# A change to a kernel

A Trainium2 kernel in raw Bass. Each change is traced through the code before it is run; then its result is given, and at the end why.

## The inputs

From the reference program:

~~~python
D_MODEL = 1024
BATCH = 1
SEQ = 256
DEPTH = 2
HEAD_DIM = 64
HEADS_A = 8
HEADS_B = 8
HEADS_C = 8
WIDTH = HEADS_A * HEAD_DIM
N_BRANCH = 3
ROPE_DIM = HEAD_DIM // 4
ROPE_THETA = 500000.0
MOBA_BLOCK = 256
MOBA_TOPK = 3
MOBA_Q_CHUNK = 32
IDX_HEADS = 8
IDX_DIM = 64
DSA_TOPK_MAX = 256
Q_BLOCK = 128
RMS_EPS = 1e-6
SECTION_SIZES = (
    WIDTH, WIDTH, WIDTH, WIDTH,
    WIDTH, WIDTH, WIDTH, WIDTH,
    WIDTH, WIDTH, WIDTH, WIDTH,
    IDX_HEADS * IDX_DIM, IDX_DIM, IDX_HEADS,
    HEADS_C,
    N_BRANCH * D_MODEL,
)
D_IN = sum(SECTION_SIZES)
SPLIT_POINTS = tuple(int(v) for v in np.cumsum(SECTION_SIZES)[:-1])
GRID_W = 64
CTX_LEN = 256
N_FOURIER_GROUPS = 4
FOURIER_GROUP_DIM = D_MODEL // 8
FOURIER_WIDTH = N_FOURIER_GROUPS * FOURIER_GROUP_DIM
N_SGU_HEADS = 4
SGU_HEAD_DIM = D_MODEL // 8
SGU_WIDTH = N_SGU_HEADS * SGU_HEAD_DIM
CHUNK = 128
EVEN_IN_WIDTH = FOURIER_WIDTH + 2 * SGU_WIDTH
EVEN_OUT_WIDTH = FOURIER_WIDTH + SGU_WIDTH
NA_HEADS = 16
def setup_inputs(seed=0):
    out = dict(first_inputs(seed))
    for name, value in second_inputs(seed + 1).items():
        if name != "x":
            out[name + "_2"] = value
    return out
def setup_inputs(seed=0):
    import zlib
    import numpy as np
    out = dict(_drawn_inputs(seed))
    spreads = {}
    factors = {'norm_gain': 3.842,
     'even_b_s_2': 3.418,
     'odd_q_g_2': 8.0,
     'odd_k_g_2': 8.0,
     'odd_rpb_2': 38.052,
     'ffn_conv_b_2': 8.0}
    for name, (base, spread) in spreads.items():
        noise = np.random.default_rng([zlib.crc32(name.encode()), seed]).standard_normal(out[name].shape)
        drawn = base * np.exp(spread * noise) if base else spread * noise
        out[name] = __import__('jax').numpy.asarray(drawn.astype(out[name].dtype))
    for name, factor in factors.items():
        out[name] = (out[name] * factor).astype(out[name].dtype)
    return out
~~~

## The kernel

This version passes the check below. Parts that the changes do not touch are left out, as marked.

~~~python
from contextlib import ExitStack
import numpy as np
import concourse.bass as bass
from concourse import mybir
F32 = mybir.dt.float32
F32R = mybir.dt.float32r
ALU = mybir.AluOpType
ACT = mybir.ActivationFunctionType
AX = mybir.AxisListType
P = 128
D = 1024
KC = D // P
SEQ = 256
# ... lines 14 to 21 left out
D_FF = 2816
FC = D_FF // P
# ... lines 24 to 104 left out
    def step(self, *names):
        self.count[self.part] += 1
        for name in names:
            self.names[(self.part, name)] = self.count[self.part]
        return 1
# ... lines 110 to 114 left out
        per = self.total("layer")
# ... lines 116 to 127 left out
    def at(self, name, before=False):
        if before and self.part == "layer":
            return self.layer * self.total("layer") + (self.total("start") + self.known.get(("layer", name), 0))
        for part in (self.part, "layer", "start"):
            if (part, name) in self.known and not (before and part == "end"):
                return self.value(part, self.known[(part, name)])
        assert not self.known, name
        return 1
# ... lines 136 to 224 left out
def end_order():
# ... lines 226 to 237 left out
    def norm(tag, s):
# ... lines 239 to 356 left out
END_JOBS = {}
# ... lines 358 to 372 left out
def program(nc, ins, out, known):
    with ExitStack() as ctx:
        at = [DMA_SCRATCH]
        def sb(name, shape, dt=F32, offset=None):
            size = 4 * int(np.prod(shape[1:]))
            if offset is None:
                offset = at[0]
                at[0] += (size + 31) // 32 * 32
            return nc.alloc_sbuf_tensor_at(name, shape, dt, offset=offset)
# ... lines 382 to 390 left out
        ones = sb("ones", [P, P])
# ... lines 392 to 461 left out
        at[0] = base
# ... lines 463 to 474 left out
        f_hi = sb("f_hi", [P, FC // 2, 512], F32R)
        f_lo_at = at[0]
        f_lo = sb("f_lo", [P, FC // 2, 512], F32R)
# ... lines 478 to 481 left out
        f_t = sb("f_t", [P, 4, 512], offset=h2_at)
        dft_f = [sb(f"dft_f{n}", [P, 4, 256], offset=h2_at + 8192 + 4096 * n) for n in range(2)]
        v_sq = sb("v_sq", [P, 4, 512], offset=f_lo_at + 8192)
        gated_b = sb("gated_b", [P, 2, 512], offset=root_at)
        u_t = sb("u_t", [P, 4, 512], offset=area)
        v_s = sb("v_s", [P, 4, 512], offset=area + 8192)
        v_sum = sb("v_sum", [P, 16], offset=area + 16384)
        v_inv = sb("v_inv", [P, 16], offset=area + 16448)
        tail = 8 * 2048
# ... lines 491 to 497 stand in the diff
        q_n = sb("q_n", [P, KC, SEQ], offset=f_hi_at + 8192)
        head_sum = sb("head_sum", [P, KC, 32], offset=f_hi_at + 16384)
        head_spread = sb("head_spread", [P, 2, P], offset=f_hi_at + 17408)
        qk_sq = sb("qk_sq", [P, 4, 512], offset=f_lo_at + 8192)
        window = sb("window", [P, SEQ], offset=f_lo_at + 16384)
        near_max = sb("near_max", [P, 2, 2], offset=f_lo_at + 18432)
        near_sum = sb("near_sum", [P, 2, 2], offset=f_lo_at + 18464)
        near_inv = sb("near_inv", [P, 4, 2], offset=f_lo_at + 18496)
        near_o = sb("near_o", [P, 2, P], offset=f_lo_at + 18560)
        near_ib = sb("near_ib", [P, 2, P], offset=f_lo_at + 19584)
        near_p = [sb(f"near_p{n}", [P, 2, 512], offset=h2_hi_at + 4096 * n) for n in range(3)]
        near_pt = sb("near_pt", [P, 2, 4, 2, P], offset=h2_hi_at + 12288)
        bias = [sb(f"bias{n}", [P, 4, SEQ], offset=c_t_at + 4096 * n if n < 2 else h2_hi_at + 20480)
# ... lines 511 to 528 left out
        bank_t = bank("bank_t", [P, 4, P])
        bank_o = bank("bank_o", [P, 512])
        bank_m = bank("bank_m", [P, 512])
        pe_steps, act_steps, dve_steps, pool_steps = (sem(f"{n}_steps") for n in ("pe", "act", "dve", "pool"))
# ... lines 533 to 540 left out
        end_loaded = sem("end_loaded")
# ... lines 542 to 547 left out
        pe_, act_, dve_, pool_ = (Steps(known.get(n)) for n in ("pe", "act", "dve", "pool"))
# ... lines 549 to 555 left out
            return 1 if kind_or_n in ("nq", "wo", "up1", "down1") else 2
        end_value, so_far = [], [16 * DEPTH * len(UNITS) // SLOTS] * SLOTS
        for u, (kind, i) in enumerate(END_UNITS):
            so_far[u % SLOTS] += 32 if kind in ("up0", "up1") else 16
            end_value.append(so_far[u % SLOTS])
        def size(kind):
            return FC // 2 * P if kind in ("down0", "down1") else UNIT
        x_streams = (x_t, c_t)
# ... lines 564 to 570 stand in the diff
            flat = [bank_s[:, 2 * t_:2 * t_ + 2, :].rearrange("p a b -> p (a b)") for t_ in range(2)]
            flat += [bank_o[:, :], bank_t[:, :, :].rearrange("p a b -> p (a b)")]
            c0, c1 = FINISH[n]
            return bank_m[:, t * P:t * P + P] if n == 2 else flat[2 * n + t][:, 0:(c1 - c0) * P]
        def backwards(t):
            dims = [list(d) for d in t.ap]
            n = dims[-1][1]
            return bass.AP(t.tensor, t.offset + n - 1, dims[:-1] + [[-1, n]])
# ... lines 579 to 581 left out
        def spread_bank(c):
            return [bank_s[:, 0:2, :].rearrange("p a k -> p (a k)"), bank_s[:, 2:4, :].rearrange("p a k -> p (a k)"),
                    bank_t[:, :, :].rearrange("p a b -> p (a b)"), bank_o][c % 4]
# ... lines 585 to 595 left out
        def _(sp):
            enter("start")
            def ada_columns(ly, n):
                return ins["ada_w"][ly].rearrange("(c p) n -> p c n", p=P)[:, :, n * 256:n * 256 + 256]
            sp.dma_start(ident[:, :], ins["ident"]).then_inc(x_loaded, 16)
            sp.dma_start(vec_in, ins["vectors"].rearrange("(a p) f -> p a f", p=P)).then_inc(x_loaded, 16)
            sp.dma_start(x_in, ins["x"][0].rearrange("(t p) f -> p t f", p=P)).then_inc(x_loaded, 16)
            for layer in range(DEPTH):
                enter("layer", layer)
                w_in_l = ins["w_in"][layer:layer + 1].rearrange("l (c p) n -> (l p) c n", p=P)
                def columns(c0, n):
                    return w_in_l[:, :, c0:c0 + n]
                for u, (kind, i) in enumerate(UNITS):
                    before = (u - SLOTS) % len(UNITS)
                    sp.wait_ge(pe_steps, pe_.at(f"unit{before}", before=u < SLOTS))
                    sp.sem_inc(sp_passed, 1)
                    slot = raw[:, u % SLOTS, :]
                    if kind == "branch":
                        n, half = divmod(i, 2)
                        src = ins["w_branch"][layer:layer + 1, n].rearrange("l (c p) n -> (l p) c n", p=P)[
                            :, :, half * 512:half * 512 + 512]
                        dst = slot.rearrange("p (c n) -> p c n", c=4)
                    else:
                        dst = slot.rearrange("p (c n) -> p c n", c=KC)
                        if kind == "out":
                            src = ins["w_out"][layer:layer + 1].rearrange("l (c p) n -> (l p) c n", p=P)[
# ... lines 622 to 626 left out
                        else:
                            section = "abc".index(kind[1]) * 4 + "qkvg".index(kind[0])
                            src = columns(section * WIDTH + i * 256, 256)
                    sp.dma_start(dst, src).then_inc(raw_loaded[u % SLOTS], 16)
                    if u == 41 and layer == DEPTH - 1:
                        sp.dma_start(c_in[:, :, :], ins["ctx"][0].rearrange("(t p) f -> p t f", p=P)
                                     ).then_inc(ctx_loaded, 16)
# ... lines 634 to 641 stand in the diff
                    for n, slot_n in enumerate(ADA_AT):
                        if u == min(slot_n + 2, len(UNITS) - 1):
                            sp.wait_ge(pe_steps, pe_.at(f"ada{(n - 1) % PACK}", before=n == 0))
                            sp.sem_inc(sp_passed, 1)
                            sp.dma_start(ada_raw[:, :].rearrange("p (c n) -> p c n", c=KC),
                                         ada_columns(*divmod(layer * PACK + n, MOD_UNITS))).then_inc(ada_loaded, 16)
            enter("end")
            for u, (kind, i) in enumerate(END_UNITS):
                if u >= SLOTS:
                    sp.wait_ge(pe_steps, pe_.at(f"unit{u - SLOTS}"))
                else:
                    sp.wait_ge(pe_steps, pe_.at(f"unit{len(UNITS) + u - SLOTS}", before=True))
                if u in LATE_LOAD:
                    t = LATE_LOAD[u]
                    n = LATE.index(t)
                    if n == 0:
                        sp.wait_ge(pe_steps, pe_.at(f"ada{PACK - 1}", before=True))
                    elif n == 1:
                        sp.wait_ge(dve_steps, dve_.at(f"h2 lo011 {KC - 1}"))
                    else:
                        sp.wait_ge(dve_steps, dve_.at(f"late ada{t - 2}"))
                    sp.dma_start(late_raw[n % 2][:, :].rearrange("p (c n) -> p c n", c=KC), ada_columns(1, t)
# ... lines 664 to 666 left out
                if kind in ("up0", "up1"):
                    src = ins["w_up"][int(kind[2])].rearrange("(c p) (g n) -> p c g n", p=P, g=2)
                    for gv in range(2):
                        sp.dma_start(slot.rearrange("p (c g n) -> p c g n", c=KC, g=2)[:, :, gv, :],
                                     src[:, :, gv, i * P:i * P + P]).then_inc(raw_loaded[u % SLOTS], 16)
                    continue
                if kind in ("down0", "down1"):
                    grp, m = divmod(i, KC)
                    rows = slice(grp * (D_FF // 2), (grp + 1) * (D_FF // 2))
                    src = ins["w_down"][int(kind[4]), rows, m * P:m * P + P].rearrange("(c p) n -> p c n", p=P)
                    dst = slot[:, 0:FC // 2 * P].rearrange("p (c n) -> p c n", c=FC // 2)
                else:
# ... lines 679 to 682 left out
                    src = ins[name].rearrange("(c p) n -> p c n", p=P)[:, :, c0 + i * 256:c0 + i * 256 + 256]
                sp.dma_start(dst, src).then_inc(raw_loaded[u % SLOTS], 16)
            for n, (c0, c1) in enumerate(FINISH):
                cols = slice(c0 * P, c1 * P)
                sp.wait_ge(act_steps, act_.at(f"out{n}"))
                sp.dma_start(out.rearrange("o (t p) f -> p (o t) f", p=P)[:, :, cols], out_sb[:, :, cols]
                             ).then_inc(stored, 16)
            sp.wait_ge(stored, 16 * len(FINISH))
        @block.tensor
        def _(pe):
# ... lines 693 to 714 left out
            for layer in range(DEPTH):
# ... lines 716 to 719 left out
                for what, *arg in ORDER:
                    if what == "unit":
# ... lines 722 to 734 left out
                        for j in range(2 if kind == "branch" else 1):
# ... lines 736 to 746 left out
                            if u == 0 or (kind, i) == ("out", 0):
                                ov = gb[:, :].rearrange("p (m t) -> p m t", m=2)
                                for c in range(KC):
                                    if u == 0:
                                        pe.wait_ge(x_gained, layer * KC + (c + 1))
                                    elif c % 2 == 0:
                                        pe.wait_ge(dve_steps, dve_.at(f"merged lo{c // 2}"))
# ... lines 754 to 990 left out
            def up_second():
                u = END_U[("up0", 1)]
                wh, wl = halves(u)
                k0, k1 = (END_JOBS[("up0", 1, j)] for j in range(2))
# ... lines 995 to 1026 left out
            for what, *arg in END:
# ... lines 1028 to 1109 left out
                elif what == "unit":
# ... lines 1111 to 1127 left out
                    pe.wait_ge(dve_steps, dve_.at(f"lo{u}"))
# ... lines 1129 to 1185 left out
                elif what == "ctx":
                    pe.wait_ge(ctx_loaded, 16)
                    pe.wait_ge(act_steps, act_.at(f"ctx h{KC - 1}"))
                    for b in range(4):
                        dst = [bank_s[:, 0:2, :], bank_s[:, 2:4, :], bank_o[:, :].rearrange("p (j t) -> p j t", j=2),
                               bank_t[:, :, :].rearrange("p (j t) n -> p j (t n)", j=2)][b]
# ... lines 1192 to 1196 left out
                elif what == "norm sum":
                    if tuple(arg) not in SUMS_INSIDE.values() and arg != ["01", 1]:
                        norm_sum(*arg)
                elif what == "norm spread":
                    if arg != ["01", 1]:
                        norm_spread(*arg)
                elif what == "sgu weights":
                    pe.wait_ge(end_loaded, 16 * END_LOADS)
                    pe.wait_ge(act_steps, act_.at("ctx3"))
                    for g_ in range(4):
                        last = nc.tensor.transpose(bank_t[:, g_, :], w_s[:, g_, :], ident[:, :])
                    last.then_inc(pe_steps, pe_.step("sgu weights"))
                elif what == "dft feature":
                    g_, = arg
                    pe.wait_ge(act_steps, act_.at("dft feature" + str(g_ - 1) if g_ else f"empty{END_JOBS[('f', 1, 1)]}"))
                    for t in range(4):
                        last = nc.tensor.matmul(bank_s[:, t, :], f_t[:, g_, t * P:t * P + P], dft_c[:, :],
                                                start=True, stop=True)
                    last.then_inc(pe_steps, pe_.step(f"dft feature{g_}"))
                elif what == "dft time":
# ... lines 1217 to 1239 stand in the diff
                    last.then_inc(pe_steps, pe_.step(f"sgu{g_}"))
                elif what == "qk sum":
                    x, half = arg
                    src = qk_sq[:, :, :].rearrange("p a (b t) -> p (a b) t", b=2) if x == "q" else qk_sq
                    nt = SEQ if x == "q" else 512
                    pe.wait_ge(odd_loaded, 16 * 3)
                    pe.wait_ge(act_steps, act_.at(f"squares{x}{half}"))
# ... lines 1247 to 1264 left out
                elif what == "near turn":
                    b, = arg
                    pe.wait_ge(act_steps, act_.at(f"near exp{b}"))
                    for hf in range(2):
                        if b:
                            pe.wait_ge(act_steps, act_.at(f"near turned{b - 1} {hf}"))
                        for kt in range(2):
                            for e in range(2):
                                dst = bank_t[:, 2 * kt + e, :] if hf == 0 else lanes(bank_m)[:, 2 * kt + e, :]
# ... lines 1274 to 1276 left out
                elif what == "near values":
# ... lines 1278 to 1282 left out
                    ob = bank_o if b % 2 == 0 else bank_g[0]
# ... lines 1284 to 1297 left out
        def _(act):
            enter("start")
            act.sem_inc(act_steps, act_.total("layer") or 1)
            act.dma_start(rope[:, :, :], ins["rope"]).then_inc(consts_loaded, 16)
            act.dma_start(causal[:, :, :], ins["causal"]).then_inc(consts_loaded, 16)
            act.dma_start(upto[:, :, :], ins["upto"]).then_inc(consts_loaded, 16)
            act.dma_start(pick[:, :], ins["pick"]).then_inc(consts_loaded, 16)
            act.dma_start(add_parts[:, :], ins["add_parts"]).then_inc(consts_loaded, 16)
# ... lines 1306 to 1317 left out
            for b in range(4):
                act.wait_ge(pe_steps, pe_.at(f"x turned{b}"))
                for j in range(2):
                    c = 2 * b + j
                    n = ROWS["norm_gain"] + c
                    nc.scalar.activation(o_hi[:, c, :], x_banks[b][:, j, :], ACT.Copy, scale=vec[:, n:n + 1]
                                         ).then_inc(act_steps, act_.step(f"x hi{c}"))
                if b % 2 == 0:
                    act.wait_ge(raw_loaded[b // 2], 16)
                    nc.scalar.activation(w_hi[:, b // 2, :], raw[:, b // 2, :], ACT.Copy
                                         ).then_inc(act_steps, act_.step(f"hi{b // 2}"))
# ... lines 1329 to 1340 left out
            for layer in range(DEPTH):
                enter("layer", layer)
                act_.again()
                def high(u):
# ... lines 1345 to 1349 left out
                    nc.scalar.activation(w_hi[:, u % SLOTS, :], raw[:, u % SLOTS, :], ACT.Copy
                                         ).then_inc(act_steps, act_.step(f"hi{u}"))
                u = 0
                for what, *arg in ORDER:
                    if what == "unit":
# ... lines 1355 to 1357 left out
                        for j in range(2 if kind == "branch" else 1):
# ... lines 1359 to 1392 left out
                            else:
                                nc.scalar.activation(dst, gb, ACT.Copy).then_inc(act_steps, act_.step(f"empty{k}"))
# ... lines 1395 to 1426 left out
                    elif what == "ctx prep" and layer == DEPTH - 1:
# ... lines 1428 to 1434 left out
                        elif i == 1:
                            act.wait_ge(ctx_ready, 2)
                            nc.scalar.activation(token_root[:, 2:4], token_root[:, 2:4], ACT.Sqrt, scale=1.0 / D,
                                                 bias=eps[:, 0:1]).then_inc(ctx_ready, 1)
# ... lines 1439 to 1485 left out
                    elif what == "scores":
# ... lines 1487 to 1496 left out
                        else:
                            act.wait_ge(dve_steps, dve_.at(f"negmax{k}"))
                            for s in range(4):
                                last = nc.scalar.activation(pb[:, s, 0:nk], pb[:, s, 0:nk], ACT.Exp,
                                                            bias=negmax[:, k % 2, s:s + 1],
# ... lines 1502 to 1542 left out
            def hidden_high(ly, i):
# ... lines 1544 to 1547 left out
                nc.scalar.activation(f_hi[:, i % (FC // 2), 0:n], hidden[:, i % 2, 0:n], ACT.Copy
                                     ).then_inc(act_steps, act_.step(f"f hi{ly} {i}"))
            for what, *arg in END:
# ... lines 1551 to 1565 left out
                elif what == "final root":
                    act.wait_ge(pe_steps, pe_.at("final sums"))
                    nc.scalar.activation(token_root[:, 0:2], bank_o[:, SUM_COL:SUM_COL + 2], ACT.Sqrt, scale=1.0 / D,
                                         bias=eps[:, 0:1]).then_inc(act_steps, act_.step("final root"))
                elif what == "second root":
                    act.wait_ge(dve_steps, dve_.at("r1 squared y"))
                    nc.scalar.activation(token_root[:, 0:2], token_r[:, 1, 0:2], ACT.Sqrt, scale=1.0 / D,
                                         bias=eps[:, 0:1]).then_inc(act_steps, act_.step("second root"))
                elif what == "x norm":
                    c, = arg
                    act.wait_ge(dve_steps, dve_.at(f"x norm{c}"))
                    nc.scalar.activation(h2_hi[:, c, 0:SEQ], h2[:, c, 0:SEQ], ACT.Identity,
                                         bias=mod[:, 0, mod_col(0) + c, 0:1]).then_inc(act_steps, act_.step(f"x hi2 {c}"))
# ... lines 1579 to 1656 left out
                elif what == "norm sum":
# ... lines 1658 to 1664 left out
                    nc.scalar.activation(token_root[:, two], bank_m[:, two], ACT.Sqrt, scale=1.0 / D,
                                         bias=eps[:, 0:1]).then_inc(act_steps, act_.step(f"root{tag}{s_}"))
                elif what == "norm spread":
# ... lines 1668 to 1671 left out
                    nc.scalar.activation(m_rstd[:, s_ * SEQ:s_ * SEQ + SEQ].rearrange("p (a t) -> p a t", a=2),
                                         bank_t[:, 2 * s_:2 * s_ + 2, :], ACT.Copy
                                         ).then_inc(act_steps, act_.step(f"rstd{tag}{s_}"))
                elif what == "chunk":
# ... lines 1676 to 1678 left out
                    if by_pool(tag, s_, c):
                        act.wait_ge(pool_steps, pool_.at(f"normed{tag}{s_} {c}"))
                        nc.scalar.activation(h2[:, c, t], h2[:, c, t], ACT.Identity, scale=m_gain[:, c, s_:s_ + 1],
                                             bias=shift).then_inc(act_steps, act_.step(f"h2{tag}{s_} {c}"))
                        act.wait_ge(act_steps, act_.last())
                        nc.scalar.activation(h2_hi[:, c, t], h2[:, c, t], ACT.Copy
                                             ).then_inc(act_steps, act_.step(f"h2 hi{tag}{s_} {c}"))
                    else:
                        act.wait_ge(dve_steps, dve_.at(f"normed{tag}{s_} {c}"))
                        nc.scalar.activation(h2_hi[:, c, t], h2[:, c, t], ACT.Identity, bias=shift
                                             ).then_inc(act_steps, act_.step(f"h2 hi{tag}{s_} {c}"))
                elif what == "sgu weights":
                    act.wait_ge(pe_steps, pe_.at("sgu weights"))
                    nc.scalar.activation(w_s_t[:, :, :], bank_t[:, :, :], ACT.Copy
                                         ).then_inc(act_steps, act_.step("sgu weights"))
                elif what == "dft feature":
                    g_, = arg
                    act.wait_ge(pe_steps, pe_.at(f"dft feature{g_}"))
                    nc.scalar.activation(dft_f[g_ % 2][:, :, :], bank_s[:, :, :], ACT.Copy
# ... lines 1698 to 1712 stand in the diff
                elif what == "qk squares":
                    x, half = arg
                    if (x, half) == ("q", 0):
                        act.wait_ge(dve_steps, dve_.at("h2 lo101 7"))
                        act.dma_start(head_sum[:, :, :], ins["head_sum"]).then_inc(odd_loaded, 16)
                        act.dma_start(head_spread[:, :, :], ins["head_spread"]).then_inc(odd_loaded, 16)
                        act.dma_start(window[:, :], ins["window"]).then_inc(odd_loaded, 16)
# ... lines 1720 to 1729 left out
                elif what == "qk sum":
                    x, half = arg
                    if half:
# ... lines 1733 to 1735 left out
                        nc.scalar.activation(m_root[:, 0:nt], bank_m[:, 0:nt], ACT.Sqrt, scale=by,
                                             bias=e_[:, 0:1]).then_inc(act_steps, act_.step(f"root{x}"))
                elif what == "near exp":
# ... lines 1739 to 1748 left out
                    for e in range(2):
                        nc.scalar.activation(near_p[b % 3][:, e, :], near_banks(b)[:, e, :], ACT.Exp,
                                             bias=near_max[:, b % 2, e:e + 1], accum_out=near_sum[:, b % 2, e:e + 1]
                                             ).then_inc(act_steps, act_.step(f"near exp{b}"))
                elif what == "near turn":
                    b, = arg
                    for hf in range(2):
                        act.wait_ge(pe_steps, pe_.at(f"near turn{b} {hf}"))
                        src = bank_t[:, :, :] if hf == 0 else bank_m[:, :].rearrange("p (a b) -> p a b", a=4)
                        nc.scalar.activation(near_pt[:, b % 2, 2 * hf:2 * hf + 2, :, :].rearrange(
                            "p k e q -> p (k e) q"), src, ACT.Copy).then_inc(act_steps,
                                                                             act_.step(f"near turned{b} {hf}"))
                elif what == "near values":
                    b, = arg
                    act.wait_ge(pe_steps, pe_.at(f"near values{b}"))
                    ob = bank_o if b % 2 == 0 else bank_g[0]
                    nc.scalar.activation(near_ib[:, b % 2, :], ob[:, P:2 * P], ACT.Copy
                                         ).then_inc(act_steps, act_.step(f"near ib{b}"))
                elif what == "near split":
# ... lines 1768 to 1770 left out
                    nc.scalar.activation(
                        f_hi[:, 0:4, :].rearrange("p a (b t) -> p (a b) t", b=2)[:, c, qt * P:qt * P + P],
                        near_o[:, b % 2, :], ACT.Copy).then_inc(act_steps, act_.step(f"near hi{b}"))
                elif what == "finish":
# ... lines 1775 to 1777 left out
                    if n == 2:
                        act.wait_ge(pe_steps, pe_.at("finish2 1"))
                        nc.scalar.activation(out_sb[:, :, cols], bank_m[:, 0:2 * P].rearrange("p (t f) -> p t f", t=2),
                                             ACT.Copy).then_inc(act_steps, act_.step("out2"))
# ... lines 1782 to 1787 left out
        def _(pool):
# ... lines 1789 to 1792 left out
            nc.gpsimd.memset(ones[:, :], 1.0).then_inc(pool_steps, pool_.step("ones"))
# ... lines 1794 to 1796 left out
            for layer in range(DEPTH):
# ... lines 1798 to 1800 left out
                for what, *arg in ORDER:
                    if what == "ada" and arg[0] % PACK:
                        i, = arg
                        pool.wait_ge(act_steps, act_.at(f"ada row{i}"))
                        if i % PACK > 1:
                            pool.wait_ge(pool_steps, pool_.at(f"ada sum{i - 1}"))
                        nc.gpsimd.tensor_tensor(ada_sum[:, :], ada_sum[:, :], ada_row[:, :], ALU.add
                                                ).then_inc(pool_steps, pool_.step(f"ada sum{i}"))
# ... lines 1809 to 1841 left out
        def _(dve):
# ... lines 1843 to 1846 left out
            def add_squares(i, n):
# ... lines 1848 to 1850 left out
                nc.vector.tensor_tensor(to, to, qk[0][:, 2 * i:2 * i + 2, :], ALU.add).then_inc(x_squared, 1)
            def x_low(c, gains):
                dve.wait_ge(act_steps, act_.at(f"x hi{c}"))
# ... lines 1854 to 1856 left out
            def first_low(u):
                dve.wait_ge(act_steps, act_.at(f"hi{u}"))
                nc.vector.tensor_tensor(w_lo[:, u % SLOTS, :], raw[:, u % SLOTS, :],
                                        w_hi[:, u % SLOTS, :].bitcast(F32), ALU.subtract).then_inc(first_lo, 1)
# ... lines 1861 to 1863 left out
            for b in range(4):
                dve.wait_ge(act_steps, act_.at(f"x hi{2 * b + 1}"))
# ... lines 1866 to 2198 left out
            for what, *arg in END:
                if what in ("ahead", "ahead lo"):
                    low(END_U[tuple(arg)])
                elif what == "late ada":
# ... lines 2203 to 2208 left out
                    for s_ in range(2 if t < 8 else 1):
# ... lines 2210 to 2212 left out
                        for c in range(1, KC):
                            own()
                            nc.vector.scalar_tensor_tensor(to[:, :], w[:, c, :], s_keep[:, s_, c:c + 1], to[:, :],
                                                           ALU.mult, ALU.add).then_inc(
                                dve_steps, dve_.step(f"late{t}", f"late ada{t}"))
                elif what == "late mod":
# ... lines 2219 to 2222 left out
                    k0, k1 = late_col(c0 // 2, 0), late_col(t0, 1)
                    dve.wait_ge(pe_steps, pe_.at(f"late sums{n}"))
                    nc.vector.tensor_tensor(mod[:, 1, c0:c1, 0], bank_s[:, 2, k0:k0 + c1 - c0], vec[:, b0 + c0:b0 + c1],
                                            ALU.add).then_inc(dve_steps, dve_.step(f"late mod{n}"))
                    if n:
                        continue
                    nc.vector.tensor_tensor(mod[:, 1, c0:16, 1], bank_s[:, 2, k1:k1 + 16 - c0], vec[:, b0 + c0:b0 + 16],
                                            ALU.add).then_inc(dve_steps, dve_.step("late mod0"))
                    gain_all("10")
                elif what == "part" and arg[0] != "vs":
# ... lines 2233 to 2236 left out
                    for m in range(2 if kind == "eo" else 1):
# ... lines 2238 to 2240 left out
                        nc.vector.scalar_tensor_tensor(xs, bank_g[k % BANKS][:, m * SEQ:m * SEQ + SEQ], gate, xs,
                                                       ALU.mult, ALU.add).then_inc(dve_steps, dve_.step(f"empty{k}"))
                elif what == "ctx split":
# ... lines 2244 to 2246 left out
                    cs, t = slice(2 * b, 2 * b + 2), slice(SEQ, 2 * SEQ)
                    dve.wait_ge(act_steps, act_.at(f"ctx h{2 * b + 1}"))
                    nc.vector.tensor_copy(h2_hi[:, cs, t], h2[:, cs, t]).then_inc(dve_steps, dve_.step(f"ctx hi{b}"))
# ... lines 2250 to 2252 left out
                elif what == "final root":
# ... lines 2254 to 2259 left out
                    nc.vector.tensor_tensor(token_r[:, 1, 0:2], bank_o[:, SUM_COL + 2:SUM_COL + 4], token_r[:, 1, 0:2],
                                            ALU.mult).then_inc(dve_steps, dve_.step("r1 squared y"))
# ... lines 2262 to 2267 left out
                elif what == "x norm":
# ... lines 2269 to 2271 left out
                    nc.vector.scalar_tensor_tensor(h2[:, c, 0:SEQ], x_t[:, c, :], fg_gain[:, c:c + 1],
                                                   bank_m[:, SEQ:2 * SEQ], ALU.mult, ALU.mult
                                                   ).then_inc(dve_steps, dve_.step(f"x norm{c}"))
                elif what == "x split":
                    c, = arg
                    dve.wait_ge(act_steps, act_.at(f"x hi2 {c}"))
                    nc.vector.scalar_tensor_tensor(h2_lo[:, c, 0:SEQ], h2[:, c, 0:SEQ],
                                                   mod[:, 0, mod_col(0) + c, 0:1], h2_hi[:, c, 0:SEQ].bitcast(F32),
                                                   ALU.add, ALU.subtract).then_inc(dve_steps, dve_.step(f"x split{c}"))
                elif what == "x prime":
                    own()
                    for c in range(KC):
                        n = ROWS["final_gain"] + c
                        nc.vector.scalar_tensor_tensor(x_t[:, c, :], x_t[:, c, :], vec[:, n:n + 1], bank_m[:, 0:SEQ],
                                                       ALU.mult, ALU.mult).then_inc(dve_steps, dve_.step("x prime"))
                elif what == "unit":
# ... lines 2288 to 2299 left out
                    if up:
# ... lines 2301 to 2304 left out
                        for tap, to, of in ((0, slice(1, SEQ), slice(0, SEQ - 1)), (2, slice(0, SEQ - 1), slice(1, SEQ))):
                            own()
                            nc.vector.scalar_tensor_tensor(cv[:, :, to], gb[:, :, of], conv_col(ly, tap, i),
                                                           cv[:, :, to], ALU.mult, ALU.add).then_inc(
# ... lines 2309 to 2313 left out
                    for j in range(end_jobs(kind, i)):
# ... lines 2315 to 2329 left out
                        for m, s_, src in todo:
                            xs = x_streams[s_][:, m, :]
                            nc.vector.scalar_tensor_tensor(xs, src, mod[:, ly, part + m, s_:s_ + 1], xs,
                                                           ALU.mult, ALU.add).then_inc(dve_steps,
# ... lines 2334 to 2338 left out
                elif what == "sums":
# ... lines 2340 to 2343 left out
                    if c:
                        own()
                        t = slice(s_ * SEQ, s_ * SEQ + SEQ)
                        nc.vector.tensor_tensor(h2[:, 0, t], h2[:, 0, t], h2[:, c, t], ALU.add).then_inc(
                            dve_steps, dve_.step(f"added{tag}{s_} {c}"))
                elif what == "norm sum":
# ... lines 2350 to 2354 left out
                elif what == "chunk":
# ... lines 2356 to 2362 left out
                    dve.wait_ge(act_steps, act_.at(f"h2 hi{tag}{s_} {c}"))
                    if by_pool(tag, s_, c):
                        nc.vector.tensor_tensor(h2_lo[:, c, t], h2[:, c, t], h2_hi[:, c, t].bitcast(F32), ALU.subtract
                                                ).then_inc(dve_steps, dve_.step(f"h2 lo{tag}{s_} {c}"))
                    else:
                        nc.vector.scalar_tensor_tensor(h2_lo[:, c, t], h2[:, c, t], shift, h2_hi[:, c, t].bitcast(F32),
                                                       ALU.add, ALU.subtract).then_inc(
# ... lines 2370 to 2379 stand in the diff
                        dve_steps, dve_.step("v sq"))
                    own()
                    nc.vector.tensor_reduce(v_sum[:, :], v_sq[:, :, :].rearrange("p t (g c) -> p (t g) c", g=4), AX.X,
                                            ALU.add).then_inc(dve_steps, dve_.step("v sum"))
                    dve.wait_ge(act_steps, act_.at("v root"))
                    nc.vector.reciprocal(v_inv[:, :], v_inv[:, :]).then_inc(dve_steps, dve_.step("v inv"))
                    own()
# ... lines 2387 to 2394 stand in the diff
                        dve_steps, dve_.step(f"gated b{g_}"))
                    dve.wait_ge(act_steps, act_.at(f"b hi{g_}"))
                    own()
                    nc.vector.tensor_tensor(f_lo[:, 4 + g_, :], gated_b[:, g_ % 2, :], f_hi[:, 4 + g_, :].bitcast(F32),
                                            ALU.subtract).then_inc(dve_steps, dve_.step(f"b lo{g_}"))
                elif what == "qk sum":
                    x, half = arg
# ... lines 2402 to 2407 left out
                elif what == "qk spread":
                    x, half = arg
                    nt = SEQ if x == "q" else 512
                    for c in range(4 * half, 4 * half + 4):
# ... lines 2412 to 2415 left out
                        nc.vector.scalar_tensor_tensor(dst, dst, vec[:, n:n + 1], src, ALU.mult, ALU.mult).then_inc(
                            dve_steps, dve_.step(f"normed{x}{c}"))
                elif what == "near scores":
# ... lines 2419 to 2423 left out
                    bt = bias[b // 2 % 3][:, 2 * (c % 2):2 * (c % 2) + 2, :]
                    nc.vector.tensor_tensor(sbk[:, :, 0:SEQ], sbk[:, :, 0:SEQ], backwards(bt), ALU.add).then_inc(
# ... lines 2426 to 2433 left out
                elif what == "near values":
                    b, = arg
                    ob = bank_o if b % 2 == 0 else bank_g[0]
                    dve.wait_ge(act_steps, act_.at(f"near ib{b}"))
                    nc.vector.tensor_tensor(near_o[:, b % 2, :], ob[:, 0:P], near_ib[:, b % 2, :], ALU.mult).then_inc(
                        dve_steps, dve_.step(f"near o{b}"))
                elif what == "near split":
# ... lines 2441 to 2443 left out
                    dve.wait_ge(act_steps, act_.at(f"near hi{b}"))
                    nc.vector.tensor_tensor(v8(f_lo), near_o[:, b % 2, :], v8(f_hi).bitcast(F32), ALU.subtract
                                            ).then_inc(dve_steps, dve_.step(f"near lo{b}"))
# ... lines 2447 to 2454 left out
def kernel(**inputs):
# ... lines 2456 to 2464 left out
    rows = np.stack([rpb[:, 4 + r:8 + r, :] for r in range(4)])
# ... lines 2466 to 2468 left out
    def build(known):
        nc = bacc.Bacc("TRN2", target_bir_lowering=False, num_devices=1)
        ins = {n: nc.dram_tensor(n, a.shape, mybir.dt.from_np(a.dtype), kind="ExternalInput").ap()
# ... lines 2472 to 2479 left out
~~~

## The check

Each version is built for the chip and then run in the instruction-level simulator with its race detector on. The run must end, and the outputs must be finite and agree with the reference within bounds. A version can fail by a data race, a semaphore race, a deadlock, NaN or inf, wrong values, a read of memory that it has not written, or a refusal by the build. The simulator fills memory that was never written with NaN and refuses most reads of bytes that still belong to an earlier tile.

## Change 1, to the kernel above

~~~diff
--- before.py
+++ after.py
@@ -491,7 +491,9 @@
         dft_t = sb("dft_t", [P, 2, 2, SEQ], offset=f_hi_at + tail)
         w_s_t = sb("w_s_t", [P, 4, P], offset=f_hi_at + tail + 4096)
         w_s = sb("w_s", [P, 4, P], offset=f_lo_at + tail + P)
-        b_s = sb("b_s", [1, 4, P], offset=f_lo_at + tail + 2048 + P)
+        b_s = sb("b_s", [33, 4, P], offset=f_lo_at + tail + 2048 + P)
+        b_r = sb("b_r", [33, 4, P], F32R, offset=f_lo_at + tail + P)
+        ones_r = sb("ones_r", [33, P], F32R, offset=f_lo_at + tail + 5120 + P)
         dft_c = sb("dft_c", [P, 2 * P], offset=f_lo_at + tail + 4096 + P)
         k_n = sb("k_n", [P, KC, 512], offset=h2_at)
         v_n = sb("v_n", [P, 4, D], offset=area)
@@ -564,7 +566,8 @@
         def ctx_bank(b):
             return [bank_s[:, 0:2, :], bank_s[:, 2:4, :], bank_t[:, :, :].rearrange("p (j t) n -> p j (t n)", j=2),
                     bank_g[2].rearrange("p (j t) -> p j t", j=2)][b]
-        END_LOADS = 4
+        END_LOADS = 5
+        HALF = SEQ // 2
         spare_bank = bank_s[:, 0:2, :].rearrange("p a t -> p (a t)")
         FINISH = ((0, 4), (4, 7), (7, KC))
         def finish_bank(n, t):
@@ -634,8 +637,9 @@
                         sp.dma_start(dft_c[:, :], ins["dft_c"]).then_inc(end_loaded, 16)
                         sp.dma_start(dft_t[:, :, :, :], ins["dft_t"]).then_inc(end_loaded, 16)
                         sp.dma_start(w_s[:, :, :], ins["w_s"].rearrange("g p q -> p g q")).then_inc(end_loaded, 16)
-                        sp.dma_start(b_s[0:1, :, :], ins["b_s"].rearrange("(o g) p -> o g p", o=1)
-                                     ).then_inc(end_loaded, 16)
+                        for r in (0, 32):
+                            sp.dma_start(b_s[r:r + 1, :, :], ins["b_s"].rearrange("(o g) p -> o g p", o=1)
+                                         ).then_inc(end_loaded, 16)
                     if u == 1:
                         sp.wait_ge(pe_steps, pe_.at("small", before=True))
                         sp.dma_start(w_small[:, :, :], columns(K_IDX0, 80)).then_inc(small_loaded, 16)
@@ -1217,23 +1221,23 @@
                     g_, = arg
                     pe.wait_ge(act_steps, act_.at(f"dft feature{g_}"))
                     if g_:
-                        pe.wait_ge(dve_steps, dve_.at(f"a lo{g_ - 1}"))
+                        pe.wait_ge(dve_steps, dve_.at(f"a fold{g_ - 1}"))
                     bt = bank_t[:, :, :].rearrange("p a b -> p (a b)")
                     for s_ in range(2):
-                        n = 0
-                        for t in range(2):
-                            for cs in range(2):
-                                last = nc.tensor.matmul(bt[:, s_ * SEQ:s_ * SEQ + SEQ],
+                        for cs in range(2):
+                            k0 = s_ * SEQ + cs * (HALF + 1)
+                            for t in range(2):
+                                last = nc.tensor.matmul(bt[:, k0:k0 + HALF + 1 - 2 * cs],
                                                         dft_f[g_ % 2][:, 2 * s_ + t, cs * P:cs * P + P],
-                                                        dft_t[:, t, cs, :], start=n == 0, stop=n == 3)
-                                n += 1
+                                                        dft_t[:, t, cs, cs:HALF + 1 - cs], start=t == 0, stop=t == 1)
                     last.then_inc(pe_steps, pe_.step(f"dft time{g_}"))
                 elif what == "sgu":
                     g_, = arg
-                    pe.wait_ge(dve_steps, dve_.at(f"gated b{g_ - 1}" if g_ else "v norm"))
+                    pe.wait_ge(dve_steps, dve_.at(f"gated b{g_ - 1}" if g_ else "bias rows"))
                     pe.wait_ge(act_steps, act_.at("ctx3"))
-                    nc.tensor.matmul(bank_o[:, :], ones[0:1, :], b_s[0:1, g_:g_ + 1, :].to_broadcast([1, 4, P]),
-                                     start=True, stop=False)
+                    for r in (32, 0):
+                        nc.tensor.matmul(bank_o[:, :], ones_r[r:r + 1, :],
+                                         b_r[r:r + 1, g_:g_ + 1, :].to_broadcast([1, 4, P]), start=r == 32, stop=False)
                     for t in range(4):
                         last = nc.tensor.matmul(bank_o[:, t * P:t * P + P], v_s[:, t, g_ * P:g_ * P + P],
                                                 w_s_t[:, g_, :], start=False, stop=t == 3)
@@ -1698,15 +1702,22 @@
                                          ).then_inc(act_steps, act_.step(f"dft feature{g_}"))
                 elif what == "dft time":
                     g_, = arg
+                    a, b = (x.rearrange("p (s k) -> p s k", s=2) for x in (
+                        f_t[:, g_, :], bank_t[:, :, :].rearrange("p a b -> p (a b)")))
                     act.wait_ge(pe_steps, pe_.at(f"dft time{g_}"))
-                    nc.scalar.activation(f_hi[:, g_, :], bank_t[:, :, :].rearrange("p a b -> p (a b)"), ACT.Copy
-                                         ).then_inc(act_steps, act_.step(f"a hi{g_}"))
+                    nc.scalar.activation(a[:, :, 0:HALF + 1], b[:, :, 0:HALF + 1], ACT.Copy
+                                         ).then_inc(act_steps, act_.step(f"a even{g_}"))
+                    nc.scalar.activation(backwards(a[:, :, HALF + 1:SEQ]), b[:, :, 1:HALF], ACT.Copy
+                                         ).then_inc(act_steps, act_.step(f"a mirror{g_}"))
                 elif what == "v norm":
                     act.wait_ge(dve_steps, dve_.at("v sum"))
                     nc.scalar.activation(v_inv[:, :], v_sum[:, :], ACT.Sqrt, scale=1.0 / P, bias=eps[:, 0:1]
                                          ).then_inc(act_steps, act_.step("v root"))
                 elif what == "sgu":
                     g_, = arg
+                    act.wait_ge(dve_steps, dve_.at(f"a fold{g_}"))
+                    nc.scalar.activation(f_hi[:, g_, :], f_t[:, g_, :], ACT.Copy
+                                         ).then_inc(act_steps, act_.step(f"a hi{g_}"))
                     act.wait_ge(dve_steps, dve_.at(f"gated b{g_}"))
                     nc.scalar.activation(f_hi[:, 4 + g_, :], gated_b[:, g_ % 2, :], ACT.Copy
                                          ).then_inc(act_steps, act_.step(f"b hi{g_}"))
@@ -2370,10 +2381,14 @@
                             dve_steps, dve_.step(f"h2 lo{tag}{s_} {c}"))
                 elif what == "dft time":
                     g_, = arg
-                    dve.wait_ge(act_steps, act_.at(f"a hi{g_}"))
-                    nc.vector.tensor_tensor(f_lo[:, g_, :], bank_t[:, :, :].rearrange("p a b -> p (a b)"),
-                                            f_hi[:, g_, :].bitcast(F32), ALU.subtract
-                                            ).then_inc(dve_steps, dve_.step(f"a lo{g_}"))
+                    a, b = (x.rearrange("p (s k) -> p s k", s=2) for x in (
+                        f_t[:, g_, :], bank_t[:, :, :].rearrange("p a b -> p (a b)")))
+                    dve.wait_ge(act_steps, act_.at(f"a mirror{g_}"))
+                    nc.vector.tensor_tensor(a[:, :, 1:HALF], a[:, :, 1:HALF], b[:, :, HALF + 1:SEQ], ALU.add
+                                            ).then_inc(dve_steps, dve_.step(f"a sum{g_}"))
+                    mirror = backwards(a[:, :, HALF + 1:SEQ])
+                    nc.vector.tensor_tensor(mirror, mirror, b[:, :, HALF + 1:SEQ], ALU.subtract
+                                            ).then_inc(dve_steps, dve_.step(f"a fold{g_}"))
                 elif what == "v norm":
                     dve.wait_ge(act_steps, act_.at(f"empty{END_JOBS[('vs', 1, 0)]}"))
                     nc.vector.tensor_tensor(v_sq[:, :, :], v_s[:, :, :], v_s[:, :, :], ALU.mult).then_inc(
@@ -2387,8 +2402,19 @@
                     vg = v_s[:, :, :].rearrange("p t (g c) -> p (t g) c", g=4)
                     nc.vector.tensor_tensor(vg, vg, v_inv[:, :].rearrange("p (a o) -> p a o", o=1).to_broadcast(
                         [P, 16, P]), ALU.mult).then_inc(dve_steps, dve_.step("v norm"))
+                    dve.wait_ge(pe_steps, pe_.at("sgu weights"))
+                    nc.vector.tensor_copy(ones_r[:, :], ones[0:33, :]).then_inc(dve_steps, dve_.step("ones r"))
+                    for r in (0, 32):
+                        nc.vector.tensor_copy(b_r[r:r + 1, :, :], b_s[r:r + 1, :, :]).then_inc(
+                            dve_steps, dve_.step(f"bias hi{r}"))
+                    own()
+                    nc.vector.tensor_tensor(b_r[32:33, :, :], b_s[32:33, :, :], b_r[32:33, :, :].bitcast(F32),
+                                            ALU.subtract).then_inc(dve_steps, dve_.step("bias rows"))
                 elif what == "sgu":
                     g_, = arg
+                    dve.wait_ge(act_steps, act_.at(f"a hi{g_}"))
+                    nc.vector.tensor_tensor(f_lo[:, g_, :], f_t[:, g_, :], f_hi[:, g_, :].bitcast(F32), ALU.subtract
+                                            ).then_inc(dve_steps, dve_.step(f"a lo{g_}"))
                     dve.wait_ge(pe_steps, pe_.at(f"sgu{g_}"))
                     own()
                     nc.vector.tensor_tensor(gated_b[:, g_ % 2, :], bank_o[:, :], u_t[:, g_, :], ALU.mult).then_inc(
~~~

### Trace

1. The hunks, in order.
- Allocation: `b_s` grows to [33,4,P]. New `b_r` (F32R, [33,4,P]) sits at the offset of `w_s`. New `ones_r` (F32R, [33,P]) sits at `f_lo_at + tail + 5120 + P`.
- Constants: `END_LOADS` goes from 4 to 5, and `HALF` = 128.
- SP: `b_s` is loaded twice, into partitions 0 and 32, on `end_loaded`.
- PE: "dft time" waits on `a fold`, and writes `bank_t` in four column groups. "sgu" waits on `bias rows`, and the bias matmul becomes two into `bank_o`, with r = 32 and then 0.
- ACT: "dft time" copies `bank_t` into `f_t[:, g_, :]` forwards and mirrored. The `a hi` step moves into "sgu" and reads `f_t`.
- DVE "dft time": add and subtract into `f_t`, with steps `a sum` and `a fold`.
- DVE "v norm": fills `ones_r` and `b_r`. The `a lo` step moves into "sgu".

2. Space, in bytes from `f_lo_at`, with `tail` = 16384. `w_s` and `b_r` take 16512 to 18560, `b_s` 18560 to 20608, `dft_c` 20608 to 21632, and `ones_r` 21632 to 22144. `f_lo` spans 11·512·4 = 22528 bytes. `ones_r` fits and overlaps none of these.

3. `end_loaded` now gets five DMAs of 16, which is 80 = `16 * END_LOADS`. The wait in "sgu weights" needs the full total, so no partial count meets it.

4. `b_r` overwrites `w_s`. The PE transposes read `w_s` and end with `pe_.step("sgu weights")`. The DVE executes `dve.wait_ge(pe_steps, pe_.at("sgu weights"))` before writing `b_r`. That wait also carries `end_loaded` ≥ 80, so both rows of `b_s` have landed. Only rows 0 and 32 of `b_s` and `b_r` are read, and both are written first. The subtract re-reads `b_r[32:33]` after `own()`. `ones` was set by the Pool at the start, and the DVE's order after that passes through lines left out.

5. DFT matmuls. For s_=0, cs=0: columns 0:129, rhs columns 0:129. For cs=1: k0=129, columns 129:256, width 127, rhs columns 1:128. For s_=1: 256:385 and 385:512. Widths agree. Each group runs t=0 with start and t=1 with stop before the next group starts. The Trainium skill, "PSUM — Partial Sum Buffer", states that a first matmul clears bits and not data, so finished groups keep their values.

6. The fold. Call the cos part C[k] and the sin part S[k], with any sign held in `dft_t`. Then a[1:128] = C + S, since b column 129+j holds S[1+j]. `backwards(a[:, :, 129:256])` starts at 255 and steps −1, so a[255−j] gets C[1+j] and then loses S[1+j]: a[256−k] = C[k] − S[k]. That is the symmetry of even and odd columns. a[0] and a[128] hold C alone, where the sine is zero. The values agree with the old sum.

7. Does overwriting `f_t[:, g_, :]` race with the "dft feature" matmuls that read it? ACT waits for `dft time{g_}` on the PE. The PE reached that after waiting on ACT's `dft feature{g_}`, which waited on the PE's `dft feature{g_}`. The chain closes it. The DVE waits on `a mirror{g_}`, the later of two ACT steps, so both copies are counted. The sum writes columns 1:128 and the fold 129:256, with no overlap between the two. `bank_t` is reused only after `a fold{g_ - 1}`, the last reader, and ACT has finished with the bank before the DVE reads it.

8. Moved waits. ACT "sgu" waits on `a fold{g_}` (DVE "dft time"). DVE "sgu" waits on `a hi{g_}`, which ACT issues before its wait on `gated b{g_}`, so there is no cycle within the step. A cycle arises if "sgu g" precedes "dft time g" in `END`; `end_order` is left out. `a lo1` writes `f_lo[:, 1]`, and `v_sq` sits at `f_lo[:, 4:8]`, so they do not meet. Consumers of `a lo` are left out; `b lo{g_}` still follows it on the DVE.

9. The bias matmuls. The old code had one bias matmul from partition 0. Now `for r in (32, 0)` issues `ones_r[32:33]` × `b_r[32:33]` with `start=True`, then at once `ones_r[0:1]` × `b_r[0:1]` with `start=False`. Both write `bank_o[:, :]`, all 512 columns on 128 partitions. Both have K=1. The Trainium skill, "TensorE: Matmul & The Clock Gate", states that the row of the tile position follows the operands' start partition, and that matmuls in distinct row groups run concurrently. So the first runs in row tile 32 and the second in row tile 0.

10. Is anything between the two? The loop body holds the matmul only: no `then_inc` on the r=32 matmul, no `pe.wait_ge` on `pe_steps`. Queue order gives start and end order, but the two overlap in time. The Trainium skill, "PSUM — Partial Sum Buffer", states that different row tiles may not access one bank at the same time, that software must synchronise them, and that two such writes into one bank × quadrant raise a collision at four or more columns. Here 512 columns in all four quadrants are shared, and the second also accumulates on what the first writes. No printed line closes this. It first occurs at g_=0 and repeats for g_=1 to 3.

11. Remaining checks on these matmuls. Start partitions 0 and 32 are legal tile positions, and lhsT and rhs share the same start. Both operands are F32R, written as F32R by the DVE copies. Row 0 holds the high part and row 32 the remainder, so the sum is the bias. With M=128 and N=512 the output fills one bank. The four `v_s` matmuls follow with `start=False` onto set bits, as before. The DVE's two-input subtract has both inputs at partition 32, the same quadrant. The odd widths 129 and 127 belong to plain F32 matmuls. No printed line points to a refusal.

12. Weighing. Space, semaphore count, aliasing, fold arithmetic and the printed waits all close. The deadlock of step 8 and a build refusal rest on unseen lines. The fault that stays open on the printed lines is the pair of unsynchronised TensorE writes from row tiles 32 and 0 into `bank_o`, present on every schedule. The forecast is a PSUM bank conflict reported at the first "sgu".

Verdict before the run: it fails with a data race (chance of passing: 35 in 100).

### Result

The version failed with a data race.

~~~text
PsumBankConflict: PSUM bank conflict (core 0): PE WRITE(bank_o) and the earlier PE WRITE(bank_o) both use PSUM bank 6, partitions 0-31, and nothing orders them: the earlier instruction is PE instruction #6054 and engine PE is only synchronized with PE instructions through #5897. PSUM collision: two Tensor Engine matmuls from different row tiles (stationary operands at SBUF partitions 32 and 0, tiling mode 32x128) write the same PSUM bank quadrant (partitions 0-127 and 0-127) without ordering. The PE array runs different row tiles of one tiling mode concurrently; on trn2 this is NRT error 1004 (PSUM_COLLISION) at 4 or more fp32 columns per matmul and silently wrong sums at 1-2 columns.
Prior Instruction I-7458 :  PE Matmult wait:S[act_steps]>=689 out=[dt.float32@bank_o_set:[[512, 128], [1, 512]]] in=[dt.float32r@b_r_142_set+16384:[[512, 1], [0, 4], [1, 128]], dt.float32r@ones_r_143_set+4096:[[128, 1], [1, 128]]] start_tensor_calc=True stop_tensor_calc=False tile_size=(32, 128) tile_position=(32, 0) 
Current Instruction I-7459 :  PE Matmult out=[dt.float32@bank_o_set:[[512, 128], [1, 512]]] in=[dt.float32r@b_r_142_set:[[512, 1], [0, 4], [1, 128]], dt.float32r@ones_r_143_set:[[128, 1], [1, 128]]] start_tensor_calc=False stop_tensor_calc=False tile_size=(32, 128) tile_position=(0, 0) 
~~~

## Trying a fix

Steps 9 and 10 found it: I-7458 (position 32) and I-7459 (position 0) both write `bank_o`, bank 6, and PE is synchronized with itself only through #5897, before #6054. A completion wait between the two bias matmuls must be supplied, for each `g_`.

~~~diff
--- before.py
+++ after.py
@@ -1237,6 +1237,10 @@
                     pe.wait_ge(act_steps, act_.at("ctx3"))
                     for r in (32, 0):
-                        nc.tensor.matmul(bank_o[:, :], ones_r[r:r + 1, :],
-                                         b_r[r:r + 1, g_:g_ + 1, :].to_broadcast([1, 4, P]), start=r == 32, stop=False)
+                        last = nc.tensor.matmul(bank_o[:, :], ones_r[r:r + 1, :],
+                                                b_r[r:r + 1, g_:g_ + 1, :].to_broadcast([1, 4, P]),
+                                                start=r == 32, stop=False)
+                        if r:
+                            last.then_inc(pe_steps, pe_.step(f"sgu bias{g_}"))
+                            pe.wait_ge(pe_steps, pe_.at(f"sgu bias{g_}"))
                     for t in range(4):
                         last = nc.tensor.matmul(bank_o[:, t * P:t * P + P], v_s[:, t, g_ * P:g_ * P + P],
~~~

The increment rides on the row-32 matmul itself, so the wait holds the row-0 matmul until the first write has landed. Four steps join `pe_steps` in the end part; named waits move with them, and later PE increments follow in order. The `v_s` matmuls after row 0 use all rows, as before. What remains is a fault hidden behind the first, in left-out waits on `a hi` or `a lo`, or in the folded values. A pass is likely. Chance of passing: 82 in 100.

The patched version passed the check.

The pass confirms that the increment on the row-32 matmul and the wait before the row-0 matmul order the pair for all four `g_`; the patched version was not run on a chip. The patch cures the fault and gives up the overlap of the two bias matmuls, which was the hazard itself. The forecast's concern over `a hi` and `a lo` rested on left-out lines, and no second fault showed.

## Why change 1 failed

The rule that decides is the one step 10 names: different row tiles (of one tiling mode, as the message adds) may not access one bank × quadrant at once, and software must order them. The message gives error 1004 from 4 fp32 columns, so a chip would be harmed too. Before the change, this step had one bias matmul, from partition 0, and so no second narrow row tile to collide with.

The trace in hindsight. Steps 9 and 10 decided it, and they hold. The recounts hold too: 16512 to 18560, 21632 to 22144 within 22528, 5 × 16 = 80, widths 129 and 127.

Step 4 (order after `ones`) and step 8 (`end_order`, consumers of `a lo`) rested on left-out lines. The failing version built and ran, which settles the doubt about a refusal. The patched version keeps the moved waits and the fold, and its pass settles the deadlock doubt and the arithmetic in the simulator. The trace named no second fault.

To carry over. When a change adds small-K matmuls whose operands start at different 32-partition offsets, check whether they write the same PSUM bank and quadrant. PE queue order does not separate different row tiles of one tiling mode; an increment on the first matmul with a semaphore wait before the second, or a single matmul over the joint rows with unused rows zeroed, removes the overlap.
